# A change to a kernel

A Trainium2 kernel in raw Bass. Each change is traced through the code before it is run; then its result is given, and at the end why.

## The inputs

From the reference program:

~~~python
D_MODEL = 1024
BATCH = 1
SEQ = 512
DEPTH = 1
CHUNK = 64
N_META = 16
BLOCK = math.gcd(N_META, CHUNK)
N_MIXERS = 2
N_LAYERS_A = (DEPTH + N_MIXERS - 1) // N_MIXERS
N_LAYERS_B = DEPTH // N_MIXERS
EPS = 1e-6
D_FF = 2816
A_HEADS = 8
A_DK = D_MODEL // 2 // A_HEADS
A_DV = D_MODEL // A_HEADS
A_CONV = 4
A_QK = A_HEADS * A_DK
A_V = A_HEADS * A_DV
A_COLS = 2 * A_QK + 2 * A_V + 2 * A_HEADS
B_HEADS = 8
B_DK = 128
B_DV = D_MODEL // B_HEADS
B_F = B_HEADS * B_DK
B_I = B_HEADS * B_DV
B_COLS = 2 * B_F + 2 * B_I
MLA_HEADS = 8
Q_LORA_RANK = 256
KV_LORA_RANK = 128
QK_NOPE_DIM = 64
QK_ROPE_DIM = 32
V_HEAD_DIM = 64
MLA_SCALE = (QK_NOPE_DIM + QK_ROPE_DIM) ** -0.5
Q_BLOCK = 128
RET_HEADS = 8
RET_HEAD_DIM = 64
RET_CHUNK = 128
D_MIX = MLA_HEADS * V_HEAD_DIM + RET_HEADS * RET_HEAD_DIM
ROPE_THETA = 10000.0
D_IN = sum(IN_SIZES)
SPLIT_POINTS = tuple(int(s) for s in np.cumsum(IN_SIZES)[:-1])
_drawn_inputs = setup_inputs
def setup_inputs(seed=0):
    out = dict(first_inputs(seed))
    for name, value in second_inputs(seed + 1).items():
        if name != "x":
            out[name + "_2"] = value
    return out
def setup_inputs(seed=0):
    import zlib
    import numpy as np
    out = dict(_drawn_inputs(seed))
    spreads = {}
    factors = {'a_conv_b': 3.867,
     'ffn1_norm_2': 8.0,
     'mix_norm_2': 5.395,
     'q_norm_2': 8.0,
     'kv_norm_2': 8.0,
     'ffn2_norm_2': 23.261}
    for name, (base, spread) in spreads.items():
        noise = np.random.default_rng([zlib.crc32(name.encode()), seed]).standard_normal(out[name].shape)
        drawn = base * np.exp(spread * noise) if base else spread * noise
        out[name] = __import__('jax').numpy.asarray(drawn.astype(out[name].dtype))
    for name, factor in factors.items():
        out[name] = (out[name] * factor).astype(out[name].dtype)
    return out
~~~

## The kernel

This version passes the check below. Parts that the changes do not touch are left out, as marked.

~~~python
from contextlib import ExitStack
import numpy as np
import concourse.bass as bass
from concourse import mybir
F32 = mybir.dt.float32
F32R = mybir.dt.float32r
I32 = mybir.dt.int32
ACT = mybir.ActivationFunctionType
ALU = mybir.AluOpType
AX_X = mybir.AxisListType.X
P = 128
D = 1024
KD = D // P
META = 16
SEQ = 512
TOK = META + SEQ
HALF = TOK // 2
DFF = 2816
KF = DFF // P
EPS = 1e-6
CH = SEQ // P
HEADS = 8
# ... lines 23 to 33 left out
RET_DIM = 64
RET = HEADS * RET_DIM
ROPE_THETA = 10000.0
NCONV = 4
HID_IN_XLO = 6
NFAST = KF - NCONV
# ... lines 40 to 45 stand in the diff
VEC = {}
_n = 0
# ... lines 48 to 59 left out
def constants():
# ... lines 61 to 67 left out
    def swap(name, rows, half):
        for m in rows:
            first = (m % (2 * half)) < half
# ... lines 71 to 86 left out
def program(nc, dram, out, stop=99):
    ctx = ExitStack()
    def sb(name, shape, dt=F32):
        return ctx.enter_context(nc.sbuf_tensor(name, shape, dt))
    def region(tensors):
        with ExitStack() as r:
            return {n: r.enter_context(nc.sbuf_tensor(n, s, dt)) for n, s, dt in tensors}
# ... lines 94 to 97 left out
    def sems(stage, names):
        return {n: ctx.enter_context(nc.semaphore(f"{stage}_{n}")) for n in names}
    hT = sb("hT", [P, KD * TOK])
# ... lines 101 to 105 left out
    wa = sb("wa", [P, 2 * TOK])
    wb = sb("wb", [P, 2 * TOK])
    sq = sb("sq", [P, 2 * TOK])
    acc = sb("acc", [P, TOK])
    rbc = sb("rbc", [P, TOK])
    vec = sb("vec", [P, NVEC])
    ident = sb("ident", [P, P])
    ones = sb("ones", [P, P])
    eps = sb("eps", [P, 1])
    halfpi = sb("halfpi", [P, 1])
    cell = sb("cell", [P, 4])
    rcol = sb("rcol", [P, CH + 1])
    small = sb("small", [P, 32])
    gateb = sb("gateb", [HEADS, 2])
    with ExitStack() as r:
        ybuf = r.enter_context(nc.sbuf_tensor("ybuf", [P, KD * TOK], F32))
    xhi = sb("xhi", [P, KD * TOK], F32R)
# ... lines 123 to 127 left out
    xlo = sb("xlo", [P, KD * TOK], F32R)
# ... lines 129 to 131 left out
    sqbuf = t["sqbuf"]
    VA = A_DV + 1
    m1 = [("qkT", [P, KD * TOK], F32), ("v", [P, CH, HEADS, VA], F32), ("v_meta", [META, HEADS, VA], F32),
          ("y", [P, KD * TOK], F32), ("E", [P, HEADS * SEQ], F32), ("tri", [P, P], F32),
          ("pairs", [HEADS, HEADS // 2 * P], F32), ("cols", [P, 4 * CH * HEADS], F32), ("kw", [P, CH, P], F32),
          ("qd", [P, 2, SEQ], F32), ("C", [P, CH, VA], F32), ("fade", [P, CH], F32), ("dn", [P, 2, CH], F32),
          ("ytok", [P, 4, SEQ], F32)]
    m1r = region([(n + "_r", shape, F32R) for n, shape, _ in m1])
    m1 = region(m1)
# ... lines 141 to 156 left out
    ps = ctx.enter_context(nc.psum_tensor("ps", [P, 8, 512], F32))
    def cols(n):
        return (0, TOK) if n == TOK else (META, SEQ)
    def tile(buf, k, n, start=0):
# ... lines 161 to 166 stand in the diff
        if n == TOK:
            return [(ps[:, b + c, 0:HALF], HALF * c, HALF) for c in range(2)]
        return [(ps[:, b, :], META, SEQ)]
    def gain(name, k):
        return vec[:, VEC[name] + k:VEC[name] + k + 1]
    def kcols(w, c0, n, k0=0, kn=KD):
        return w[k0 * P:(k0 + kn) * P, c0:c0 + n].rearrange("(k p) n -> p k n", p=P)
    FFN_PIECES = [[8, 9, 10, 11, 12, 13, 14, 15], [18, 19, 20, 21, 16, 17], [0, 1, 2, 3, 4, 5, 6, 7]]
    DOWN_UNITS = [(m, q) for q in range(len(FFN_PIECES)) for m in range(2)]
    DOWN_UNITS += [(m, q) for m in range(2, KD) for q in range(len(FFN_PIECES))]
    HID_ORDER = [k for piece in FFN_PIECES for k in piece]
    NU_UP, NU_DOWN = 2 * KF, KD * len(FFN_PIECES)
    NU_FFN = NU_UP + NU_DOWN
# ... lines 180 to 197 left out
    FFNS = [
        dict(gate=f_in[0], gc=0, up=f_in[0], uc=DFF, down=f_out[0], n=TOK, norm=("norm_gains", 0), post=8),
        dict(gate=f_in[1], gc=0, up=f_in[1], uc=DFF, down=f_out[1], n=SEQ, norm=("norm_gains", 32), post=40),
        dict(gate=dram["ffn1_w_gate_2"][0], gc=0, up=dram["ffn1_w_up_2"][0], uc=0, down=dram["ffn1_w_down_2"][0],
             n=SEQ, norm=("ffn1_norm_2", 0), post=None),
        dict(gate=dram["ffn2_w_gate_2"][0], gc=0, up=dram["ffn2_w_up_2"][0], uc=0, down=dram["ffn2_w_down_2"][0],
             n=SEQ, norm=("ffn2_norm_2", 0), post=None),
    ]
    U_M1 = NU_FFN
# ... lines 207 to 218 left out
    hi_done, lo_done, unit_done = (ctx.enter_context(nc.semaphore(n)) for n in ("hi_done", "lo_done", "unit_done"))
    def slot_view(buf, u, a, n):
# ... lines 221 to 227 stand in the diff
                   hi_S4=("w_hi", 6), hi_S3=("w_hi", 7), hi_A22=("w_hi", 10), m1_kept=("kept", 1), m5_kept=("kept", 2),
                   u2_kept=("kept", 3), S1=("w_sum", 1), S2=("w_sum", 2), S4=("w_sum", 3), S3=("w_sum", 4),
# ... lines 230 to 232 left out
    norm_s, out_s = sems("norm", NORM), sems("out", OUTP)
    res_s = sems("res", ["t_ready", "h_ready"])
    ffn_s = sems("ffn", ["gate_scaled", "silu_done", "banks_free", "hid", "hid_hi", "hid_ready",
# ... lines 236 to 252 stand in the diff
                        "state_ready", "num_done", "den_ready", "scaled", "y_turned", "y_ready", "y_hi", "y_split"])
    a2 = sems("mix2", ["const", "pos", "decay", "raw_ready", "swapped", "swap_used", "roped", "angle", "trig",
# ... lines 255 to 260 left out
    fin_s = sems("fin", ["t_ready", "turned", "kept_act", "stored"])
    steps = {e: ctx.enter_context(nc.semaphore(f"{e}_step")) for e in ("dve", "act")}
# ... lines 263 to 267 left out
    def load_ffn(sp, i):
        f = FFNS[i]
        u0 = f["u0"]
# ... lines 271 to 287 left out
        for j, (m, q) in enumerate(DOWN_UNITS):
            piece = FFN_PIECES[q]
# ... lines 290 to 344 left out
    def pool_lo(pool, u0, u1):
        def lo(u, r=0):
            pool.wait_ge(hi_done, SLOTS * r + (u + 1))
            pool.tensor_tensor(wlo[:, u % SLOTS, :], raw[:, u % SLOTS, :], whi[:, u % SLOTS, :].bitcast(F32),
                               ALU.subtract).then_inc(lo_done, 1)
        whole = (u1 - u0) // SLOTS
        if whole > 0:
            with pool.Fori(0, whole) as r:
                for j in range(SLOTS):
                    lo(u0 + j, r)
        for u in range(u0 + whole * SLOTS, u1):
            lo(u)
    def pool_res(pool, i, n):
# ... lines 358 to 363 stand in the diff
        pool.tensor_tensor(dec, dec, dec_back, ALU.mult).then_inc(a2["dec_ready"], 1)
    def pool_queries(pool, m):
# ... lines 366 to 368 left out
        if m >= 2:
            pool.wait_ge(a2["out_done"], m - 1)
# ... lines 371 to 375 left out
        pool.tensor_tensor(x, x, m2["qdec"][:, 2 * m + 1:2 * m + 2, :].broadcast_to([P, CH, P]), ALU.mult) \
            .then_inc(a2["qb_ready"], 1)
# ... lines 378 to 384 stand in the diff
                .then_inc(sem, by)
# ... lines 386 to 405 left out
        return u0 + NU_UP
    def prog_gpsimd(pool):
        pool_lo(pool, 0, AHEAD)
# ... lines 409 to 419 stand in the diff
        pool_lo(pool, U_M2 + 11 + AHEAD, U_M2 + 16 + AHEAD)
# ... lines 421 to 440 left out
    def split_to(act, last):
        while cursor[0] <= min(last + AHEAD, UNITS - 1):
            split_hi(act, cursor[0])
            cursor[0] += 1
    def act_root(act, i):
        at, n = r_at[i], R_TOK.get(i, SEQ)
        c0 = 0 if n == TOK else 1
        act.wait_ge(r_s["sums"], at["sums"] + 1)
        act.activation(rcol[:, c0:], ps[:, 7, c0:CH + 1], ACT.Sqrt, scale=1.0 / D, bias=eps[:, :]) \
           .then_inc(r_s["root"], 1)
# ... lines 451 to 461 stand in the diff
            act.wait_ge(source, offset + k + 1)
            act.activation(tile(xhi, k, n), tile(hT, k, n), ACT.Copy, scale=gain(name, g0 + k)) \
               .then_inc(s["hi_ready"], 1)
            if squares:
                act.activation(tile(sqbuf, k, n), tile(hT, k, n), ACT.Square).then_inc(s["sq_ready"], 1)
    def act_ffn(act, i):
        f, s, n = FFNS[i], fast_s, FFNS[i]["n"]
        c_s, c_at, u0 = ffn_s, ffn_at[i], f["u0"]
# ... lines 470 to 474 left out
        def x_hi(names, ready, wanted):
            for name, count_ in zip(names, wanted):
                act.wait_ge(ready, count_)
                act.activation(x_operand(xop, name, 0, n), x_operand(xop_f, name, 1, n), ACT.Copy) \
                   .then_inc(c_s["x_hi"], 1)
# ... lines 480 to 591 left out
        cursor[0] = u0 + NU_UP + AHEAD + 1
    def split_to_conv(act, u0, last):
# ... lines 594 to 614 stand in the diff
            split_to(act, u0 + m)
            if m >= 1:
# ... lines 617 to 624 left out
        act.activation(gc, gc, ACT.Ln, bias=ones[0:HEADS, 0:1]).then_inc(s["softplus"], 1)
        split_to(act, u0 + 9)
        act.wait_ge(s["rows_ready"], 4)
        act.activation(gc, gc, ACT.Exp, scale=-1.0).then_inc(s["rows_exp"], 1)
# ... lines 629 to 635 left out
        def decays(h):
            act.wait_ge(s["bc_done"], h + 1)
            for c in range(CH):
                act.activation(e_tile(h)[:, c * P:(c + 1) * P], ps[:, BC_BANK[h], c * P:(c + 1) * P], ACT.Exp,
                               bias=m1["cols"][:, c * HEADS + h:c * HEADS + h + 1]).then_inc(s["E_ready"], 1)
# ... lines 641 to 668 left out
        s, u0 = a2, U_M2
# ... lines 670 to 748 left out
        act.activation(inv, inv, ACT.Exp, scale=-0.5).then_inc(a2["rroot"], 1)
# ... lines 750 to 759 left out
        s, u0 = a3, U_M2 + 20
# ... lines 761 to 815 left out
    def prog_scalar(act):
# ... lines 817 to 838 left out
        split_to(act, U_M1)
        act_root(act, N1)
        act.dma_start(m1["tri"][:, :], dram["const"][:, CONST["tri"]]).then_inc(a1["const"], 16)
# ... lines 842 to 855 stand in the diff
        act_out(act, 3, SEQ, True, FFNS[2]["u0"] + NU_UP, 3, norm=(4, "mix_norm_2"))
        act.dma_start(m2["RS"][:, 0, :].bitcast(I32), dram["positions_2"].broadcast_to([P, SEQ])) \
# ... lines 858 to 877 left out
        for c in range(CH):
            for j in range(2):
                g = 2 * c + j
                act.wait_ge(fin_s["turned"], g + 1)
                act.activation(fin["otok"][:, c, j * 512:(j + 1) * 512], ps[:, g % 4, :], ACT.Copy,
                               scale=rcol[:, c + 1:c + 2]) \
# ... lines 884 to 888 left out
    def e_tile(h, buf=None):
        return (m1["E"] if buf is None else buf)[:, h * SEQ:(h + 1) * SEQ]
    def y_part(h):
        at = h // 2 + 4 * (h % 2)
        return [m1r["qkT_r"][:, at * TOK:at * TOK + SEQ], e_tile(h, m1r["E_r"])]
# ... lines 894 to 900 left out
    def done(i, name, st):
        (r, c), (sem, at) = st, FAST_AT[name]
        step = FAST[sem]
        value = fast_at[i][sem] + step * c + at
# ... lines 905 to 908 left out
        at = (2 * (FFNS[i]["u0"] % SLOTS) + MULTS.index(name)) % (2 * SLOTS)
# ... lines 910 to 913 left out
        return dict(A11=g[:, 0:512], A12=g[:, 512:1024], A21=w[:, 0:512], A22=w[:, 512:1024])
# ... lines 915 to 924 left out
        first = x_offset("A11" if k < 4 else "A12", 1) + (k % 4) * h
        second = (x_offset("S2", 0) if k < 4 else x_offset("S4", 1)) + (k % 4) * h
        step = second - first
        return xop_f[:, first:first + 2 * step].rearrange("p (a n) -> p a n", a=2)[:, :, 0:h]
    def hid_hi_tile(k, n):
        o, w = cols(n)
        at = HID_ORDER.index(k) * TOK + o
        return xop[:, at:at + w]
    def hid_lo_tile(k, n):
        o, w = cols(n)
        if k >= HID_IN_XLO:
            return hid_r[:, k * TOK + o:k * TOK + o + w]
        at = (KF + k) * TOK + o
        return xop[:, at:at + w]
# ... lines 939 to 993 left out
    def pt_tile(u, j):
# ... lines 995 to 1000 stand in the diff
        v.wait_ge(s["root"], at["root"] + 1)
        v.reciprocal(rcol[:, c0:], rcol[:, c0:]).then_inc(s["recip"], 1)
    def r_ready(v, i):
        v.wait_ge(r_s["ready"], r_at[i]["ready"] + (2 if i in R_TOK else 1))
    def lo_of_x(v, i, k, n, name, g0):
        v.wait_ge(norm_s["hi_ready"], norm_at[i]["hi_ready"] + k + 1)
# ... lines 1007 to 1012 stand in the diff
                v.wait_ge(steps["dve"], count)
            step_count["dve"] += 1
            return v.tensor_tensor(tile(sqbuf, a, n), tile(sqbuf, a, n), tile(sqbuf, b, n), ALU.add) \
                    .then_inc(steps["dve"], 1)
        if k % 2 == 1:
            v.wait_ge(norm_s["sq_ready"], norm_at[i]["sq_ready"] + k + 1)
            add(k - 1, k)
        if k % 4 == 3:
            add(k - 3, k - 1, step_count["dve"])
        if k == KD - 1:
            v.wait_ge(steps["dve"], step_count["dve"])
            v.memset(cell[:, 0:1], 0.0).then_inc(norm_s["summed"], 1)
    def dve_norm(v, i, n, name, g0, squares=False):
# ... lines 1026 to 1029 left out
    def dve_ffn(v, i, rms, name, g0):
        f, s, n = FFNS[i], fast_s, FFNS[i]["n"]
        c_s, c_at, u0 = ffn_s, ffn_at[i], f["u0"]
# ... lines 1033 to 1049 left out
        def scaled():
            for k in range(KD):
                ins = v.scalar_tensor_tensor(out=x_halves(k, n), scalar=gain(name, g0 + k),
                                             in0=hT[:, k * TOK + o:(k + 1) * TOK].rearrange("p (a n) -> p a n", a=2),
                                             in1=(rbc[:, :] if n == TOK else ps[:, 6, :]).rearrange("p (a n) -> p a n", a=2),
                                             op0=ALU.mult, op1=ALU.mult)
                if k % 4 == 3:
                    ins.then_inc(c_s["x_ready"], 1)
        def differences():
            part = lambda name: x_operand(xop_f, name, 1, n)
# ... lines 1060 to 1102 left out
        def lo(st, name):
            v.wait_ge(*done(i, "hi_" + name, st))
            if name == "S2":
                v.wait_ge(*done(i, "S4", st))
            v.tensor_tensor(operand(wlo, i, name), ps[:, 7, :] if name == "S1" else operand(stage, i, name),
                            operand(whi, i, name).bitcast(F32), ALU.subtract).then_inc(s["w_lo_dve"], 1)
# ... lines 1109 to 1197 left out
    def free_ffn(v):
        v.memset(cell[:, 0:1], 0.0).then_inc(ffn_s["banks_free"], 2)
    def free_sums(v, n):
        v.memset(tile(sq, 1, n), 0.0).then_inc(out_s["acc_done"], 1)
        v.memset(tile(acc, 0, n), 0.0).then_inc(out_s["acc_done"], 1)
# ... lines 1203 to 1230 stand in the diff
            r_ready(v, rms)
            r0 = tile(rbc, 0, n)
        else:
            v.wait_ge(r_s["spread"], r_at[rms]["spread"] + 1)
            r0 = ps[:, 6, :]
        v.tensor_tensor(tile(wa, 0, n), tile(value, 0, n), r0, ALU.mult).then_inc(s["t_ready"], 1)
        v.wait_ge(s["t_ready"], at["t_ready"] + 1)
        v.tensor_tensor(tile(hT, 0, n), tile(hT, 0, n), tile(wa, 0, n), ALU.add).then_inc(s["h_ready"], 1)
        if n == SEQ:
            r_ready(v, rms)
        for k in range(1, KD + 2):
            if k < KD:
                if k >= 2:
                    v.wait_ge(s["h_ready"], at["h_ready"] + k - 1)
                v.tensor_tensor(tile(wa, k % 2, n), tile(value, k, n), tile(rbc, 0, n), ALU.mult).then_inc(s["t_ready"], 1)
            if k >= 2:
                lo_of_x(v, norm, k - 2, n, name, g0)
    def dve_mlstm(v):
        s, u0 = a1, U_M1
# ... lines 1250 to 1291 left out
        last = chunks(gb[:, META:TOK])[:, 0:CH - 1, P - 1:P].broadcast_to([HEADS, CH - 1, P])
# ... lines 1293 to 1379 left out
            v.tensor_tensor(out[:, :, 0:CH - 1], num[:, :, :, 0:A_DV], r.broadcast_to([P, 2, CH - 1, A_DV]), ALU.mult)              .then_inc(s["scaled"], 1)
            for i in range(2):
                v.tensor_scalar(out[:, i, CH - 1], ps[:, 5 * i, 0:A_DV], dn[:, i, CH - 1:], None, ALU.mult)                  .then_inc(s["scaled"], 1)
# ... lines 1383 to 1436 left out
        s, u0 = a2, U_M2
# ... lines 1438 to 1445 left out
        def angles(j, co, si, first=0, last=8):
# ... lines 1447 to 1598 left out
        s, u0 = a3, U_M2 + 20
# ... lines 1600 to 1683 left out
    def prog_vector(v):
# ... lines 1685 to 1687 left out
        v.tensor_copy(vec[:, 0:NGAINS], ps[:, 5, 0:NGAINS]).then_inc(init["h_ready"], 1)
# ... lines 1689 to 1693 left out
            v.tensor_copy(hv[:, k, META:TOK], ps[:, k % 4, :]).then_inc(init["h_ready"], 1)
        v.wait_ge(init["turned"], KD + 3)
        v.tensor_copy(vec[:, NGAINS:], ps[:, 5, NGAINS:NVEC]).then_inc(init["h_ready"], 1)
# ... lines 1697 to 1701 left out
        dve_out(v, 0, TOK, ybuf, NU_UP, 3, gains=(8, 0.5))
        dve_rms(v, R0)
        dve_res(v, 0, TOK, ybuf, R0, 1, "norm_gains", 16)
        for k in range(1, KD):
            sum_square(v, 1, k, TOK)
# ... lines 1707 to 1726 stand in the diff
        dve_out(v, 3, SEQ, hT, FFNS[2]["u0"] + NU_UP, 3, add=0.5, norm=(4, "mix_norm_2"))
        dve_rms(v, N4)
# ... lines 1729 to 1737 left out
        for k in range(KD):
            v.wait_ge(out_s["v_ready"], out_at[5]["v_ready"] + k + 3)
            v.tensor_scalar(fin["fin"][:, k, :], tile(hT, k, SEQ), gain("final_norm_2", k), None, ALU.mult) \
# ... lines 1741 to 1748 stand in the diff
            for o, x in zip(outs, rhs):
                ins = pe.matmul(o, lhs[l], x[r], start=first and n == 0, stop=last and n == 2)
            n += 1
        return ins
    def w_tile(u, k, n=P, c0=0, width=P):
        return [w[:, u % SLOTS, k * n + c0:k * n + c0 + width] for w in (whi, wlo)]
    def x_cols(k, o, w):
        return [x[:, k * TOK + o:k * TOK + o + w] for x in (xhi, xlo)]
    def project(pe, b, n, u, norm=None, width=P, wn=P, before_last=None):
# ... lines 1758 to 1766 left out
    def column_sums(pe, sources, n):
        chunks = ([(0, 0)] if n == TOK else []) + [(c + 1, META + c * P) for c in range(CH)]
        for c, o in chunks:
            for q, (buf, o0) in enumerate(sources):
                ins = pe.matmul(ps[:, 7, c:c + 1], buf[:, o0 + o:o0 + o + P], ones[:, 0:1], start=q == 0,
                                stop=q == len(sources) - 1, skip_group_check=True)
        ins.then_inc(r_s["sums"], 1)
    def sum_out(pe, i, n):
# ... lines 1775 to 1780 stand in the diff
    def first_tiles(pe, norm, n, banks, units):
        for k in range(KD):
            pe.wait_ge(norm_s["x_ready"], norm_at[norm]["x_ready"] + k + 1)
            for b, u in zip(banks, units):
                if k == 0:
                    pe.wait_ge(lo_done, u + 1)
# ... lines 1787 to 1790 left out
    def spread(pe, rms):
        pe.wait_ge(r_s["recip"], r_at[rms]["recip"] + 1)
        if rms in R_TOK:
            pe.transpose(ps[:, 7, 16:16 + META], rcol[0:META, 0:1].broadcast_to([META, P]), ident[0:META, 0:META])
        for c in range(CH):
            ins = pe.transpose(ps[:, 6, c * P:(c + 1) * P], rcol[:, c + 1:c + 2].broadcast_to([P, P]), ident[:, :])
        ins.then_inc(r_s["spread"], 1)
    def pe_ffn(pe, i, norm, rms, acc_of=None):
        f, s, at, n, u0 = FFNS[i], ffn_s, ffn_at[i], FFNS[i]["n"], FFNS[i]["u0"]
        def unit(r, b, g, between=None):
            u = u0 + 2 * b + g
            pe.wait_ge(lo_done, r * 4 + (u + 1))
            pe.wait_ge(s["banks_free"], at["banks_free"] + r * 2 + (b + 1))
            p = pieces((4 * g + 2 * b) if n == TOK else (2 * g + b), n)
            for k in range(KD):
                if between is not None:
                    between(k)
                ins = product(pe, [o for o, _, _ in p], w_tile(u, k), [x_cols(k, o, w) for _, o, w in p],
                              k == 0, k == KD - 1)
            ins.then_inc(unit_done, 1)
        def operand(k):
            pe.wait_ge(norm_s["x_ready"], norm_at[norm]["x_ready"] + k + 1)
        def sums(k):
            if k == (1 if n == TOK else KD - 2):
                sum_norm(pe, norm, n)
            if n == TOK and k == KD - 3:
                spread(pe, rms)
# ... lines 1818 to 1824 stand in the diff
            unit(0, 1, 0, spreading)
        else:
            pe.wait_ge(s["banks_free"], at["banks_free"] + 1)
            first_tiles(pe, norm, n, (0, 4) if n == TOK else (0, 2), (u0, u0 + 1))
# ... lines 1829 to 1835 stand in the diff
        pe_fast(pe, i)
        u0 += NU_UP
        v_at = out_at[[0, 2, 3, 5][i]]["v_ready"]
        def tile_of(m, k, u):
            p = pieces(4 * (m % 2) if n == TOK else 4 + m % 2, n)
            hids = [hid_hi_tile(k, n), hid_lo_tile(k, n)]
# ... lines 1842 to 1847 stand in the diff
                pe.wait_ge(lo_done, u0 + 2 * q + m + 1)
            for k in piece:
                pe.wait_ge(s["hid_ready"], at["hid_ready"] + HID_ORDER.index(k) + 1)
                for m in range(2):
# ... lines 1852 to 1864 stand in the diff
        def multiply(name, bank_, start):
            w = [operand(buf, i, name) for buf in (whi, wlo)]
            x = [x_operand(xop, name, low, n) for low in range(2)]
            pe.wait_ge(c_s["x_lo"], c_at["x_lo"] + MULTS.index(name) + 1)
            for k in range(4):
                for q, (l, r) in enumerate(((0, 0), (0, 1), (1, 0))):
                    ins = pe.matmul(ps[:, bank_, 0:h], w[l][:, k * P:(k + 1) * P], x[r][:, k * h:(k + 1) * h],
                                    start=start and k == 0 and q == 0, stop=k == 3 and q == 2, skip_group_check=True)
            return ins
        def m4(st):
            r, c = st
            last = r is None and c == NFAST - 1
# ... lines 1877 to 1886 left out
        def body(st):
            r, c = st
            a, b, d = acc_banks(c)
            first = r is None and c == 0
# ... lines 1891 to 1924 left out
    def pe_mlstm(pe):
        s, u0 = a1, U_M1
# ... lines 1927 to 2082 left out
        numerators(3)
        out_units(2, 4)
# ... lines 2085 to 2096 stand in the diff
            pe.wait_ge(s["raw_ready"], r + 4)
            if r >= 2:
# ... lines 2099 to 2106 left out
        for e in range(12):
# ... lines 2108 to 2110 left out
            ready = 4 if e == 0 else None
# ... lines 2112 to 2231 left out
        s, u0 = a3, U_M2 + 20
# ... lines 2233 to 2360 left out
    def prog_tensor(pe):
# ... lines 2362 to 2372 left out
        for k in range(KD):
            if k >= 4:
                pe.wait_ge(init["h_ready"], k - 2)
# ... lines 2376 to 2379 left out
        pe.transpose(ps[:, 5, 0:NVEC], vrows[:, :], ident[0:NVEC, 0:NVEC]).then_inc(init["turned"], 1)
        pe.wait_ge(init["const"], 32)
        pe_ffn(pe, 0, 0, N0)
        sum_out(pe, 0, TOK)
# ... lines 2384 to 2396 stand in the diff
        pe_ffn(pe, 3, 5, N5, 4)
        sum_out(pe, 5, SEQ)
        for c in range(CH):
            for j in range(2):
# ... lines 2401 to 2403 left out
                for k in range(4):
                    pe.wait_ge(fin_s["t_ready"], 4 * j + k + 1)
# ... lines 2406 to 2430 left out
    for name, value in inputs.items():
# ... lines 2432 to 2442 left out
~~~

## The check

Each version is built for the chip and then run in the instruction-level simulator with its race detector on. The run must end, and the outputs must be finite and agree with the reference within bounds. A version can fail by a data race, a semaphore race, a deadlock, NaN or inf, wrong values, a read of memory that it has not written, or a refusal by the build. The simulator fills memory that was never written with NaN and refuses most reads of bytes that still belong to an earlier tile.

## Change 1, to the kernel above

~~~diff
--- before.py
+++ after.py
@@ -40,6 +40,9 @@
 SLOTS = 4
 UNIT = 1024
 STARTED = 1
+SPLIT = {1: 3, 2: 1}
+LAG = 3
+HW = SEQ // 2
 AHEAD = SLOTS - 1
 VEC_ROWS = [("norm_gains", 48), ("ffn1_norm_2", 8), ("mix_norm_2", 8), ("ffn2_norm_2", 8), ("final_norm_2", 8),
             ("q_norm_2", 2), ("kv_norm_2", 1), ("a_conv_b", 8), ("a_conv_w", 32)]
@@ -161,6 +164,14 @@
         o, w = cols(n)
         ap = buf[:, bass.ds(k * TOK + o, w)]
         return ap.rearrange("p (a n) -> p a n", a=2) if n == TOK else ap
+    def half_tile(buf, k, half):
+        o = k * TOK + META + HW * half
+        return buf[:, o:o + HW]
+    def part(buf, k, n, half):
+        return tile(buf, k, n) if half is None else half_tile(buf, k, half)
+    def out_steps(i):
+        s = SPLIT.get(i, 0)
+        return [(j, None) for j in range(KD - s)] + [(j, half) for half in range(2) for j in range(KD - s, KD)][:2 * s]
     def bank(b, n, rows=P):
         return ps[0:rows, b:b + 2, 0:HALF] if n == TOK else ps[0:rows, b, :]
     def pieces(b, n):
@@ -221,7 +232,7 @@
         return buf[:, u % SLOTS, 0:a * n].rearrange("p (a n) -> p a n", a=a)
     init = sems("init", ["x0", "x1", "x2", "x3", "meta", "ident", "gains", "vecs", "const", "turned", "h_ready", "eps"])
     NORM = ["sq_ready", "summed", "hi_ready", "x_ready"]
-    OUTP = ["v_ready", "sq_ready", "acc_done"]
+    OUTP = ["v_ready", "sq_ready", "acc_done", "half_done"]
     FAST = dict(mult=7, w_hi=7, kept=3, w_sum=4, w_lo_dve=3, w_lo_pool=4, A21=1, silu=1, c22=1, gate=1)
     FAST_AT = dict(M1=("mult", 1), M5=("mult", 2), M6=("mult", 4), M2=("mult", 5), M3=("mult", 6), M7=("mult", 7),
                    M4=("mult", 10), hi_A11=("w_hi", 1), hi_S1=("w_hi", 2), hi_S2=("w_hi", 4), hi_A12=("w_hi", 5),
@@ -236,17 +247,24 @@
                          "x_ready", "x_diff", "x_hi", "x_lo"])
     fast_s = sems("fast", FAST)
     r_s = sems("rms", ["sums", "root", "recip", "spread", "ready"])
-    norm_at = [dict(sq_ready=KD * i, summed=i, hi_ready=KD * i, x_ready=KD * i) for i in range(6)]
-    out_at = [dict(v_ready=(KD + 2) * i, sq_ready=KD * i, acc_done=(KD + 2) * i) for i in range(6)]
-    res_at = [dict(t_ready=KD * i, h_ready=KD * i) for i in range(3)]
+    HALVED_NORM, HALVED_RES = (2, 3), (1, 2)
+    before_norm = [KD * (i + sum(j in HALVED_NORM for j in range(i))) for i in range(6)]
+    norm_at = [dict(sq_ready=KD * i, summed=i, hi_ready=before_norm[i], x_ready=before_norm[i]) for i in range(6)]
+    before_out = [sum(KD + SPLIT.get(j, 0) for j in range(i)) for i in range(6)]
+    out_at = [dict(v_ready=before_out[i] + 2 * i, sq_ready=before_out[i], acc_done=before_out[i] + 2 * i - sum(j in SPLIT for j in range(i)),
+                   half_done=before_out[i] - KD * i) for i in range(6)]
+    before_res = [KD * (i + sum(j in HALVED_RES for j in range(i))) for i in range(3)]
+    res_at = [dict(t_ready=before_res[i], h_ready=before_res[i]) for i in range(3)]
     ffn_at = [dict(gate_scaled=NCONV * i, silu_done=NCONV * i, banks_free=(NCONV + 2) * i, hid=KF * i, hid_hi=KF * i,
                    hid_ready=KF * i, x_ready=2 * i, x_diff=4 * i, x_hi=7 * i, x_lo=7 * i)
               for i in range(4)]
     fast_at = [{n: NFAST * step * i for n, step in FAST.items()} for i in range(4)]
     N0, R0, N1, R1, N2, R2, N3, N4, N5, N6 = range(10)
     R_TOK = {N0: TOK, R0: TOK, N1: TOK}
-    r_at = [dict(sums=i, root=i, recip=i, spread=i,
-                 ready=sum(2 if j in R_TOK else 1 for j in range(i))) for i in range(10)]
+    R_HALVED = (R1, R2)
+    before_r = [i + sum(j in R_HALVED for j in range(i)) for i in range(10)]
+    r_at = [dict(sums=before_r[i], root=before_r[i], recip=before_r[i], spread=before_r[i],
+                 ready=sum(2 if j in R_TOK else 0 if j in R_HALVED else 1 for j in range(i))) for i in range(10)]
     a1 = sems("mlstm", ["const", "z_ready", "conv_done", "qk_ready", "pad", "gates_read", "neg_abs", "softplus",
                         "rows_ready", "rows_exp", "v_ready", "rows_turned", "cols_ready", "bc_done", "E_ready", "E_masked",
                         "og_raw", "og_ready", "k_turned", "q_spread", "kd_ready", "qd_ready", "dots", "S_ready", "U_done",
@@ -358,6 +376,19 @@
         for k in range(1, KD):
             pool.wait_ge(res_s["t_ready"], res_at[i]["t_ready"] + k + 1)
             pool.tensor_tensor(tile(hT, k, n), tile(hT, k, n), tile(wa, k % 2, n), ALU.add).then_inc(res_s["h_ready"], 1)
+    def pool_res_half(pool, i, half, first, last):
+        at = KD * half
+        for k in range(first, last):
+            pool.wait_ge(res_s["t_ready"], res_at[i]["t_ready"] + at + k + 1)
+            h = half_tile(hT, k, half)
+            pool.tensor_tensor(h, h, half_tile(wa, k % 2, half), ALU.add).then_inc(res_s["h_ready"], 1)
+    def pool_transition(pool, i, u, u_next):
+        pool_lo(pool, u, u_next + 2)
+        pool_res_half(pool, i, 0, 1, 4)
+        pool_lo(pool, u_next + 2, u_next + 3)
+        pool_res_half(pool, i, 0, 4, KD)
+        pool_lo(pool, u_next + 3, u_next + 4)
+        pool_res_half(pool, i, 1, 1, KD)
     def pool_decays(pool):
         pool.wait_ge(a2["dec_exp"], 2 * HEADS)
         dec = m2["dec"][:, :, :]
@@ -378,7 +409,7 @@
     def pool_ffn(pool, i):
         f, s, n = FFNS[i], fast_s, FFNS[i]["n"]
         u0 = f["u0"]
-        pool_lo(pool, u0 + AHEAD, u0 + 2 * NCONV)
+        pool_lo(pool, u0 + (SLOTS if i in (1, 2) else AHEAD), u0 + 2 * NCONV)
         def lo(st, name, source, sem, by):
             pool.wait_ge(*done(i, "hi_" + name, st))
             pool.tensor_tensor(operand(wlo, i, name), source, operand(whi, i, name).bitcast(F32), ALU.subtract) \
@@ -409,11 +440,9 @@
         u = pool_ffn(pool, 0)
         pool_lo(pool, u, U_M1 + AHEAD)
         pool_res(pool, 0, TOK)
-        pool_lo(pool, U_M1 + AHEAD, FFNS[1]["u0"] + AHEAD)
-        pool_res(pool, 1, SEQ)
+        pool_transition(pool, 1, U_M1 + AHEAD, FFNS[1]["u0"])
         u = pool_ffn(pool, 1)
-        pool_lo(pool, u, FFNS[2]["u0"] + AHEAD)
-        pool_res(pool, 2, SEQ)
+        pool_transition(pool, 2, u, FFNS[2]["u0"])
         u = pool_ffn(pool, 2)
         pool_lo(pool, u, U_M2 + 11 + AHEAD)
         pool_decays(pool)
@@ -451,11 +480,14 @@
         if i == N6:
             return
         act.wait_ge(r_s["spread"], at["spread"] + 1)
-        if i in (R1, R2):
-            act.wait_ge(res_s["t_ready"], res_at[1 if i == R1 else 2]["t_ready"] + 1)
         act.activation(rbc[:, META:TOK], ps[:, 6, :], ACT.Copy).then_inc(r_s["ready"], 1)
         if n == TOK:
             act.activation(rbc[:, 0:META], ps[:, 7, 16:16 + META], ACT.Copy).then_inc(r_s["ready"], 1)
+    def act_root_half(act, i, half):
+        act.wait_ge(r_s["sums"], r_at[i]["sums"] + half + 1)
+        c = 1 + 2 * half
+        act.activation(rcol[:, c:c + 2], ps[:, 7, c:c + 2], ACT.Sqrt, scale=1.0 / D, bias=eps[:, :]) \
+           .then_inc(r_s["root"], 1)
     def act_norm(act, i, n, source, offset, squares, name, g0):
         s, at = norm_s, norm_at[i]
         for k in range(KD):
@@ -594,21 +626,56 @@
         split_to(act, min(u0 + last, u0 + 2 * NCONV - 1 - AHEAD))
     def out_done(j, per):
         return 6 if per == 3 and j < 2 else per * (j + 1)
+    def act_out_step(act, i, n, add, u0, per, norm, p):
+        s, at = out_s, out_at[i]
+        j, half = out_steps(i)[p]
+        act.wait_ge(s["acc_done"], at["acc_done"] + p + (1 if p > KD else 2))
+        if add:
+            act.wait_ge(s["v_ready"], at["v_ready"] + p + 3)
+            value = tile(hT, j, n)
+        else:
+            if half == 0:
+                act.wait_ge(s["half_done"], at["half_done"] + j - KD + SPLIT[i] + 1)
+            else:
+                act.wait_ge(unit_done, STARTED + u0 + out_done(j, per))
+            value = out_bank(i, p, n, half)
+        act.activation(part(sq, j % 2, n, half), value, ACT.Square).then_inc(s["sq_ready"], 1)
+        if norm is not None:
+            act.activation(tile(xhi, j, n), value, ACT.Copy, scale=gain(norm[1], j)).then_inc(norm_s["hi_ready"], 1)
     def act_out(act, i, n, add, u0, per, norm=None):
-        s, at = out_s, out_at[i]
         split_to(act, u0 - 1)
-        for j in range(KD):
-            split_to(act, u0 + max(per * (j + 1) - 1, 5 if per == 3 else 0))
-            act.wait_ge(s["acc_done"], at["acc_done"] + j + 2)
-            if add:
-                act.wait_ge(s["v_ready"], at["v_ready"] + j + 3)
-                value = tile(hT, j, n)
-            else:
-                act.wait_ge(unit_done, STARTED + u0 + out_done(j, per))
-                value = out_bank(i, j % 4, n)
-            act.activation(tile(sq, j % 2, n), value, ACT.Square).then_inc(s["sq_ready"], 1)
-            if norm is not None:
-                act.activation(tile(xhi, j, n), value, ACT.Copy, scale=gain(norm[1], j)).then_inc(norm_s["hi_ready"], 1)
+        for p in range(KD):
+            j, half = out_steps(i)[p]
+            if half is None:
+                split_to(act, u0 + max(per * (j + 1) - 1, 5 if per == 3 else 0))
+            else:
+                split_to(act, u0 + per * (KD - SPLIT[i]))
+            act_out_step(act, i, n, add, u0, per, norm, p)
+    def act_transition(act, i, u0, per, rms, norm, name, g0):
+        s, u_next, res = norm_s, u0 + per * KD, res_at[i]["h_ready"]
+        def x_hi(k, half):
+            act.wait_ge(res_s["h_ready"], res + KD * half + k + 1)
+            act.activation(half_tile(xhi, k, half), half_tile(hT, k, half), ACT.Copy, scale=gain(name, g0 + k)) \
+               .then_inc(s["hi_ready"], 1)
+        last = KD + SPLIT[i] - 1
+        act_root_half(act, rms, 0)
+        for q in range(2):
+            if q < SPLIT[i] - 1:
+                act_out_step(act, i, SEQ, False, u0, per, None, KD + q)
+            split_to(act, u_next + 1 + q - AHEAD)
+        x_hi(0, 0)
+        x_hi(1, 0)
+        act_out_step(act, i, SEQ, False, u0, per, None, last)
+        x_hi(2, 0)
+        x_hi(3, 0)
+        act_root_half(act, rms, 1)
+        x_hi(4, 0)
+        split_to(act, u_next + 3 - AHEAD)
+        for k in range(5, KD):
+            x_hi(k, 0)
+        for k in range(KD):
+            x_hi(k, 1)
+            act.activation(tile(sqbuf, k, SEQ), tile(hT, k, SEQ), ACT.Square).then_inc(s["sq_ready"], 1)
     def act_mlstm(act):
         s, u0 = a1, U_M1
         for m in range(8):
@@ -842,14 +909,12 @@
         act.dma_start(m1["pairs"][:, :], dram["const"][0:HEADS, CONST["pairs"]]).then_inc(a1["const"], 16)
         act_mlstm(act)
         act_out(act, 1, SEQ, False, U_M1 + 25, 1)
-        act_root(act, R1)
-        act_norm(act, 2, SEQ, res_s["h_ready"], res_at[1]["h_ready"], True, "norm_gains", 32)
+        act_transition(act, 1, U_M1 + 25, 1, R1, 2, "norm_gains", 32)
         split_to(act, FFNS[1]["u0"])
         act_root(act, N2)
         act_ffn(act, 1)
         act_out(act, 2, SEQ, False, FFNS[1]["u0"] + NU_UP, 3)
-        act_root(act, R2)
-        act_norm(act, 3, SEQ, res_s["h_ready"], res_at[2]["h_ready"], True, "ffn1_norm_2", 0)
+        act_transition(act, 2, FFNS[1]["u0"] + NU_UP, 3, R2, 3, "ffn1_norm_2", 0)
         split_to(act, FFNS[2]["u0"])
         act_root(act, N3)
         act_ffn(act, 2)
@@ -995,6 +1060,7 @@
         return m3["PT"][:, u % 2, j * SEQ:(j + 1) * SEQ]
     def sums_of(g):
         return m3["sums"][:, g, :].rearrange("p (c j) -> p c j", j=QUAD)
+    SPREAD_BANK = (6, 5)
     def dve_rms(v, i):
         s, at, n = r_s, r_at[i], R_TOK.get(i, SEQ)
         c0 = 0 if n == TOK else 1
@@ -1007,6 +1073,11 @@
         v.scalar_tensor_tensor(out=tile(xlo, k, n), in0=tile(hT, k, n), scalar=gain(name, g0 + k),
                                in1=tile(xhi, k, n).bitcast(F32), op0=ALU.mult, op1=ALU.subtract) \
          .then_inc(norm_s["x_ready"], 1)
+    def pair_squares(v, i, pairs):
+        for k in range(0, 2 * pairs, 2):
+            v.wait_ge(norm_s["sq_ready"], norm_at[i]["sq_ready"] + k + 2)
+            ins = v.tensor_tensor(tile(sqbuf, k, SEQ), tile(sqbuf, k, SEQ), tile(sqbuf, k + 1, SEQ), ALU.add)
+        ins.then_inc(norm_s["summed"], 1)
     def sum_square(v, i, k, n):
         def add(a, b, *needs):
             for count in needs:
@@ -1203,28 +1274,73 @@
     def free_out(v, i, n):
         free_sums(v, n)
         v.memset(cell[:, 2:3], 0.0).then_inc(out_s["v_ready"], 2)
+    def dve_out_step(v, i, n, value, u0, per, gains, add, norm, p):
+        s, at = out_s, out_at[i]
+        j, half = out_steps(i)[p]
+        if p != KD:
+            last_half = out_steps(i)[p - 1][1] if p > 0 else None
+            if at["sq_ready"] + p > 0:
+                v.wait_ge(s["sq_ready"], at["sq_ready"] + p)
+            v.wait_ge(s["acc_done"], at["acc_done"] + p + (1 if p > KD else 2))
+            a = part(acc, 0, n, last_half)
+            v.tensor_tensor(a, a, part(sq, (j + 1) % 2, n, last_half), ALU.add).then_inc(s["acc_done"], 1)
+        if add is None:
+            v.wait_ge(s["sq_ready"], at["sq_ready"] + p + 1)
+            g0, factor = gains
+            ins = v.tensor_scalar(part(value, j, n, half), out_bank(i, p, n, half), gain("norm_gains", g0 + j), factor,
+                                  ALU.mult, ALU.mult)
+            ins.then_inc(s["v_ready"], 1)
+        else:
+            v.wait_ge(unit_done, STARTED + u0 + out_done(j, per))
+            v.scalar_tensor_tensor(out=tile(value, j, n), in0=out_bank(i, j, n), scalar=add,
+                                   in1=tile(value, j, n), op0=ALU.mult, op1=ALU.add).then_inc(s["v_ready"], 1)
+        if norm is not None:
+            v.wait_ge(norm_s["hi_ready"], norm_at[norm[0]]["hi_ready"] + j + 1)
+            v.scalar_tensor_tensor(out=tile(xlo, j, n), in0=tile(value, j, n), scalar=gain(norm[1], j),
+                                   in1=tile(xhi, j, n).bitcast(F32), op0=ALU.mult, op1=ALU.subtract) \
+             .then_inc(norm_s["x_ready"], 1)
     def dve_out(v, i, n, value, u0, per, gains=None, add=None, norm=None):
-        s, at = out_s, out_at[i]
-        for j in range(KD):
-            if at["sq_ready"] + j > 0:
-                v.wait_ge(s["sq_ready"], at["sq_ready"] + j)
-            v.wait_ge(s["acc_done"], at["acc_done"] + j + 2)
-            v.tensor_tensor(tile(acc, 0, n), tile(acc, 0, n), tile(sq, (j + 1) % 2, n), ALU.add) \
-             .then_inc(s["acc_done"], 1)
-            if add is None:
-                v.wait_ge(s["sq_ready"], at["sq_ready"] + j + 1)
-                g0, factor = gains
-                v.tensor_scalar(tile(value, j, n), out_bank(i, j, n), gain("norm_gains", g0 + j), factor,
-                                ALU.mult, ALU.mult).then_inc(s["v_ready"], 1)
-            else:
-                v.wait_ge(unit_done, STARTED + u0 + out_done(j, per))
-                v.scalar_tensor_tensor(out=tile(value, j, n), in0=out_bank(i, j, n), scalar=add,
-                                       in1=tile(value, j, n), op0=ALU.mult, op1=ALU.add).then_inc(s["v_ready"], 1)
-            if norm is not None:
-                v.wait_ge(norm_s["hi_ready"], norm_at[norm[0]]["hi_ready"] + j + 1)
-                v.scalar_tensor_tensor(out=tile(xlo, j, n), in0=tile(value, j, n), scalar=gain(norm[1], j),
-                                       in1=tile(xhi, j, n).bitcast(F32), op0=ALU.mult, op1=ALU.subtract) \
-                 .then_inc(norm_s["x_ready"], 1)
+        for p in range(KD):
+            dve_out_step(v, i, n, value, u0, per, gains, add, norm, p)
+    def dve_recips(v, i, half):
+        c = 1 + 2 * half
+        v.wait_ge(r_s["root"], r_at[i]["root"] + half + 1)
+        v.reciprocal(rcol[:, c:c + 2], rcol[:, c:c + 2]).then_inc(r_s["recip"], 1)
+    def dve_transition(v, i, value, u0, per, gains, rms, norm, name, g0):
+        s, at = res_s, res_at[i]
+        def scaled(k, half):
+            if k == 0:
+                v.wait_ge(r_s["spread"], r_at[rms]["spread"] + half + 1)
+            if k >= 2:
+                v.wait_ge(s["h_ready"], at["h_ready"] + KD * half + k - 1)
+            v.tensor_tensor(half_tile(wa, k % 2, half), half_tile(value, k, half), ps[:, SPREAD_BANK[half], 0:HW], ALU.mult) \
+             .then_inc(s["t_ready"], 1)
+        def lo(k, half):
+            v.wait_ge(norm_s["hi_ready"], norm_at[norm]["hi_ready"] + KD * half + k + 1)
+            v.scalar_tensor_tensor(out=half_tile(xlo, k, half), in0=half_tile(hT, k, half), scalar=gain(name, g0 + k),
+                                   in1=half_tile(xhi, k, half).bitcast(F32), op0=ALU.mult, op1=ALU.subtract) \
+             .then_inc(norm_s["x_ready"], 1)
+        def step(p):
+            dve_out_step(v, i, SEQ, value, u0, per, gains, None, None, p)
+        first = KD + SPLIT[i] - 1
+        dve_recips(v, rms, 0)
+        for half in range(2):
+            scaled(0, half)
+            v.wait_ge(s["t_ready"], at["t_ready"] + KD * half + 1)
+            h = half_tile(hT, 0, half)
+            v.tensor_tensor(h, h, half_tile(wa, 0, half), ALU.add).then_inc(s["h_ready"], 1)
+            for k in range(1, KD + 2):
+                if k < KD:
+                    scaled(k, half)
+                if half == 0 and SPLIT[i] == 3 and k in (2, 4):
+                    step(KD + k // 2 - 1)
+                if half == 0 and k == 5:
+                    step(first)
+                if half == 0 and k == 6:
+                    dve_recips(v, rms, 1)
+                if k >= 2:
+                    lo(k - 2, half)
+        pair_squares(v, norm, 3)
     def dve_res(v, i, n, value, rms, norm, name, g0):
         s, at = res_s, res_at[i]
         if n == TOK:
@@ -1707,20 +1823,14 @@
         dve_rms(v, N1)
         dve_mlstm(v)
         dve_out(v, 1, SEQ, m1["y"], U_M1 + 25, 1, gains=(24, 1.0))
-        dve_rms(v, R1)
+        dve_transition(v, 1, m1["y"], U_M1 + 25, 1, (24, 1.0), R1, 2, "norm_gains", 32)
         free_ffn(v)
-        dve_res(v, 1, SEQ, m1["y"], R1, 2, "norm_gains", 32)
-        for k in range(1, KD):
-            sum_square(v, 2, k, SEQ)
         dve_rms(v, N2)
         dve_ffn(v, 1, N2, "norm_gains", 32)
         free_sums(v, SEQ)
         dve_out(v, 2, SEQ, ybuf, FFNS[1]["u0"] + NU_UP, 3, gains=(40, 0.5))
-        dve_rms(v, R2)
+        dve_transition(v, 2, ybuf, FFNS[1]["u0"] + NU_UP, 3, (40, 0.5), R2, 3, "ffn1_norm_2", 0)
         free_ffn(v)
-        dve_res(v, 2, SEQ, ybuf, R2, 3, "ffn1_norm_2", 0)
-        for k in range(1, KD):
-            sum_square(v, 3, k, SEQ)
         dve_rms(v, N3)
         dve_ffn(v, 2, N3, "ffn1_norm_2", 0)
         free_sums(v, SEQ)
@@ -1741,8 +1851,10 @@
              .then_inc(fin_s["t_ready"], 1)
         dve_rms(v, N6)
     NORM_OF_FFN = [0, 2, 3, 5]
-    def out_bank(i, j, n):
-        return bank(4 * (j % 2) if n == TOK else j % 2 + {1: 2, 4: 0}.get(i, 4), n)
+    def out_bank(i, p, n, half=None):
+        if half is not None:
+            return ps[:, 4 + p % 2, 0:HW]
+        return bank(4 * (p % 2) if n == TOK else p % 2 + {1: 2 if p < 2 else 4, 4: 0}.get(i, 4), n)
     def product(pe, outs, lhs, rhs, first, last):
         n = 0
         for l, r in ((0, 0), (0, 1), (1, 0)):
@@ -1775,6 +1887,57 @@
         pe.wait_ge(out_s["acc_done"], out_at[i]["acc_done"] + KD + 2)
         pe.wait_ge(out_s["sq_ready"], out_at[i]["sq_ready"] + KD)
         column_sums(pe, [(acc, 0), (sq, (KD - 1) % 2 * TOK)], n)
+    def sum_half(pe, i, half):
+        steps, c0 = KD + half * SPLIT[i], 2 * half
+        last = (KD - 1) % 2 * TOK
+        pe.wait_ge(out_s["acc_done"], out_at[i]["acc_done"] + KD + 2 + half * (SPLIT[i] - 1))
+        pe.wait_ge(out_s["sq_ready"], out_at[i]["sq_ready"] + steps)
+        for q, (buf, o) in enumerate(((acc, 0), (sq, last))):
+            for c in (c0, c0 + 1):
+                ins = pe.matmul(ps[:, 7, c + 1:c + 2], buf[:, o + META + c * P:o + META + (c + 1) * P], ones[:, 0:1],
+                                start=q == 0 and c == c0, stop=q == 1, skip_group_check=True)
+        ins.then_inc(r_s["sums"], 1)
+    def spread_half(pe, rms, half):
+        pe.wait_ge(r_s["recip"], r_at[rms]["recip"] + half + 1)
+        for c in range(2):
+            j = 2 * half + c + 1
+            ins = pe.transpose(ps[:, SPREAD_BANK[half], c * P:(c + 1) * P], rcol[:, j:j + 1].broadcast_to([P, P]), ident[:, :])
+        ins.then_inc(r_s["spread"], 1)
+    def first_halves(pe, i, rms, norm, banks, units):
+        at = norm_at[norm]["x_ready"]
+        def multiply(b, u, k, half):
+            pe.wait_ge(norm_s["x_ready"], at + KD * half + k + 1)
+            w, x = w_tile(u, k), x_cols(k, META + HW * half, HW)
+            for q, (l, r) in enumerate(((0, 0), (0, 1), (1, 0))):
+                ins = pe.matmul(ps[:, b, HW * half:HW * (half + 1)], w[l], x[r], start=half == 0 and k == 0 and q == 0,
+                                stop=k == KD - 1 and q == 2, skip_group_check=True)
+            return ins
+        for k in range(KD + LAG):
+            for b, u, lag in zip(banks, units, (0, 0, LAG)):
+                if k == lag:
+                    pe.wait_ge(lo_done, u + 1)
+                if lag <= k < KD + lag:
+                    multiply(b, u, k - lag, 0)
+            if k == 1:
+                sum_half(pe, i, 1)
+            if k == 3:
+                spread_half(pe, rms, 1)
+        for k in range(KD):
+            for b, u in zip(banks, units):
+                ins = multiply(b, u, k, 1)
+                if k == KD - 1:
+                    ins.then_inc(unit_done, 1)
+    def sum_squares(pe, i, part):
+        if part == 0:
+            pe.wait_ge(norm_s["summed"], norm_at[i]["summed"] + 1)
+        else:
+            pe.wait_ge(norm_s["sq_ready"], norm_at[i]["sq_ready"] + KD)
+        for k in ((0, 2, 4), (6, 7))[part]:
+            for c in range(CH):
+                ins = pe.matmul(ps[:, 7, c + 1:c + 2], sqbuf[:, k * TOK + META + c * P:k * TOK + META + (c + 1) * P],
+                                ones[:, 0:1], start=k == 0 and c == 0, stop=k == KD - 1, skip_group_check=True)
+        if part == 1:
+            ins.then_inc(r_s["sums"], 1)
     def sum_norm(pe, i, n):
         pe.wait_ge(norm_s["summed"], norm_at[i]["summed"] + 1)
         column_sums(pe, [(sqbuf, 0), (sqbuf, 4 * TOK)], n)
@@ -1818,7 +1981,15 @@
         def spreading(k):
             if n == SEQ and k == 1:
                 spread(pe, rms)
-        if acc_of is not None:
+        def halved(k):
+            if k in (1, 2):
+                sum_squares(pe, norm, k - 1)
+            if k == 6:
+                spread(pe, rms)
+        if norm in HALVED_NORM:
+            pe.wait_ge(s["banks_free"], at["banks_free"])
+            first_halves(pe, i, R1 if i == 1 else R2, norm, (0, 2, 1), (u0, u0 + 1, u0 + 2))
+        elif acc_of is not None:
             sum_out(pe, acc_of, n)
             unit(0, 0, 0, operand)
             unit(0, 0, 1)
@@ -1829,7 +2000,7 @@
             unit(0, 1, 0, sums)
         if n == TOK:
             pe.wait_ge(r_s["ready"], r_at[rms]["ready"] + 2)
-        unit(0, 1, 1, spreading if acc_of is None else None)
+        unit(0, 1, 1, halved if norm in HALVED_NORM else spreading if acc_of is None else None)
         for q in range(2, NCONV):
             for g in range(2):
                 unit(q // 2, q % 2, g)
@@ -1842,6 +2013,24 @@
             o0 = cols(n)[0]
             return product(pe, [o for o, _, _ in p], w_tile(u, k - min(FFN_PIECES[q])),
                            [[x[:, o - o0:o - o0 + w] for x in hids] for _, o, w in p], k == HID_ORDER[0], k == HID_ORDER[-1])
+        def half_of_tile(half):
+            pe.wait_ge(out_s["v_ready"], v_at + KD + half)
+            for q, piece in enumerate(FFN_PIECES):
+                u = u0 + NU_DOWN - len(FFN_PIECES) + q
+                if half == 0:
+                    pe.wait_ge(lo_done, u + 1)
+                for k in piece:
+                    hids = [x[:, HW * half:HW * (half + 1)] for x in (hid_hi_tile(k, n), hid_lo_tile(k, n))]
+                    ins = product(pe, [ps[:, 4 + (KD - 1 + half) % 2, 0:HW]], w_tile(u, k - min(piece)), [hids],
+                                  k == HID_ORDER[0], k == HID_ORDER[-1])
+                    if half == 1 and k == FFN_PIECES[0][2]:
+                        sum_half(pe, 2, 0)
+                    if half == 1 and k == FFN_PIECES[0][6]:
+                        spread_half(pe, R2, 0)
+                if half == 1:
+                    ins.then_inc(unit_done, 1)
+            if half == 0:
+                ins.then_inc(out_s["half_done"], 1)
         pe.wait_ge(out_s["v_ready"], v_at + 2)
         for q, piece in enumerate(FFN_PIECES):
             for m in range(2):
@@ -1852,13 +2041,17 @@
                     ins = tile_of(m, k, u0 + 2 * q + m)
                     if k == piece[-1]:
                         ins.then_inc(unit_done, 1)
-        for j in range(6, NU_DOWN):
+        whole = NU_DOWN - (len(FFN_PIECES) if i == 1 else 0)
+        for j in range(6, whole):
             m, q = DOWN_UNITS[j]
             pe.wait_ge(out_s["v_ready"], v_at + m + 1)
             pe.wait_ge(lo_done, u0 + j + 1)
             for k in FFN_PIECES[q]:
                 ins = tile_of(m, k, u0 + j)
             ins.then_inc(unit_done, 1)
+        if i == 1:
+            for half in range(2):
+                half_of_tile(half)
     def pe_fast(pe, i):
         f, s, n = FFNS[i], fast_s, FFNS[i]["n"]
         c_s, c_at, h = ffn_s, ffn_at[i], half_of(n)
@@ -2085,12 +2278,23 @@
         for h in (6, 7):
             turn(h)
         out_units(4, KD)
-        for m in range(2, KD):
-            pe.wait_ge(out_s["v_ready"], out_at[1]["v_ready"] + m + 1)
-            pe.wait_ge(lo_done, u0 + 25 + m + 1)
+        for p in range(2, KD + SPLIT[1]):
+            m, half = out_steps(1)[p]
+            pe.wait_ge(out_s["v_ready"], out_at[1]["v_ready"] + p + 1)
+            if half != 1:
+                pe.wait_ge(lo_done, u0 + 25 + m + 1)
+            at = slice(0, SEQ) if half is None else slice(HW * half, HW * (half + 1))
             for k in range(KD):
-                ins = product(pe, [ps[:, 2 + m % 2, :]], w_tile(u0 + 25 + m, k), [y_part(k)], k == 0, k == KD - 1)
-            ins.then_inc(unit_done, 1)
+                ins = product(pe, [out_bank(1, p, SEQ, half)], w_tile(u0 + 25 + m, k), [[y[:, at] for y in y_part(k)]],
+                              k == 0, k == KD - 1)
+                if p == KD and k == 2:
+                    sum_half(pe, 1, 0)
+                if p == KD and k == KD - 2:
+                    spread_half(pe, R1, 0)
+            if half == 0:
+                ins.then_inc(out_s["half_done"], 1)
+            else:
+                ins.then_inc(unit_done, 1)
     def pe_mix2(pe):
         s, u0 = a2, U_M2
         def swap(r):
@@ -2384,13 +2588,7 @@
         spread(pe, R0)
         pe.wait_ge(r_s["ready"], r_at[R0]["ready"] + 2)
         pe_mlstm(pe)
-        sum_out(pe, 1, SEQ)
-        spread(pe, R1)
-        pe.wait_ge(r_s["ready"], r_at[R1]["ready"] + 1)
         pe_ffn(pe, 1, 2, N2)
-        sum_out(pe, 2, SEQ)
-        spread(pe, R2)
-        pe.wait_ge(r_s["ready"], r_at[R2]["ready"] + 1)
         pe_ffn(pe, 2, 3, N3)
         pe_mix2(pe)
         pe_mla(pe)
~~~

### Trace

1. Hunks in order.
 - Constants SPLIT, LAG, HW=256, and helpers half_tile, part, out_steps.
 - Semaphore half_done, and new bases for out, norm, res and rms.
 - Pool: pool_res_half and pool_transition; pool_ffn starts at u0+SLOTS for i 1, 2.
 - ACT: act_root loses the t_ready wait; act_root_half, act_out_step and act_transition added.
 - DVE: pair_squares, dve_out_step, dve_recips, dve_transition.
 - out_bank: banks 4/5 for i=1 from p=2, halves on 4+p%2.
 - PE: sum_half (bank 7), spread_half (banks 6, 5), first_halves (banks 0, 2, 1), sum_squares, half_of_tile, new pe_mlstm tail. sum_out, spread and the ready waits are removed for R1, R2.

2. Step lists. `out_steps(1)` has 11 entries: j 0..4 whole, (5,0),(6,0),(7,0),(5,1),(6,1),(7,1). `out_steps(2)` has 9: 0..6 whole, (7,0),(7,1). Others have 8, since `[:0]` is empty. before_out is 0, 8, 19, 28. Out 1 gives v_ready 2+11=13 and acc_done 2+10=12 (p=8 has no add); the bases grow by 13 and by 10+3-1=12. Out 2 gives 11 and 10; the bases agree. half_done grows 3, then 1; base 3 for i=2 agrees.

3. Are all squares summed once for i=1? p=5 adds tile 0 whole (`last_half` None), p=6 adds tile 1 half 0, p=7 adds tile 0 half 0. Step 7 leaves j=7 half 0 in sq tile 1. p=8 skips the add, and its square goes to tile 1 half 1. p=9 adds that, p=10 adds tile 0 half 1, and j=7 half 1 stays in tile 1. sum_half 0 waits acc_done +10 and sq_ready +8; half 1 waits +12 and +11. Each half gets acc plus the last square, eight terms. For i=2 the waits are 10/8 and 10/9, also right.

4. Can ACT overwrite sq early? p=10 writes tile 1 half 1 after acc_done +11, which is the add of p=9 that read it. p=9 waits +10 and writes tile 0 half 1, last read by the add of p=5. PE's half-0 sum reads tile 1 half 0 only. Same-engine adds on acc are separated by the acc_done wait.

5. Out banks. PE p waits `v_ready + p + 1`, so DVE steps 0..p-2 are done and bank 4+p%2 is empty. Bank 4 at p=2 needs DVE step 0, which follows all of the mLSTM work on DVE and, by sq_ready, on ACT. half_of_tile waits v_at+8 for bank 5 (step 5 done) and v_at+9 for bank 4 (step 6 done). ACT and DVE reads of one bank are ordered by `sq_ready + p + 1`.

6. Does the i=1 handoff deadlock? PE p=8 does sum_half 0 at k=2; ACT's step 7 has half_done 3. ACT does root 0, DVE reciprocates, PE spreads at k=6, and unit_done reaches u0+6. ACT then takes steps 8 and 9. PE p=10 needs DVE step 8, which DVE issues at k=2 before `lo(0)`. ACT step 10 needs acc_done +11, from DVE step 9 at k=4, ahead of `lo(2)`. DVE step 10 at k=5 needs only ACT's step 10. PE's sum_half 1 follows operands 0 and 1, which ACT and DVE give earlier. Root 1 comes after x_hi(3,0), the reciprocal at k=6, and spread_half 1 at k==3 needs x_ready 4 only. No cycle.

7. Weight slots. The half steps call split_to(u0+5), reaching unit 8, whose slot held unit 4, finished. Units 5, 6, 7 stay through half 1. ACT's q=0 split needs p=8 done, q=1 needs p=9, the last needs p=10. Pool takes u_next+1, then +2 between residual parts, then +3; ACT splits each before waiting on the residual that follows. pool_ffn resumes at u0+4, so no unit is repeated. For i=2 the first pieces of half 1 release units 21 and 22 in the same way.

8. Could h_ready be met by the wrong engine? DVE adds k=0 of half 1 while pool adds half 0. Before that DVE runs lo(7,0), waiting hi_ready +8; ACT's x_hi(7,0) waited h_ready +8, so all pool adds are in. Pool's half 1 waits t_ready +10, behind the DVE add. That closes the mixed count.

9. Residual scratch. Half 1 of wa is separate memory; k≥2 waits `KD * half + k - 1`, so the add that read this tile is complete.

10. Early xhi and xlo writes at i=2. ybuf is released before xhi is allocated, so they may share bytes. x_hi(k,0) writes half 0 of tile k after its residual was formed, and half 1 is untouched. The placement of xop against xlo is left out; HID_IN_XLO hints that hid tiles lie there. Only lo(0,0) and lo(1,0) can precede the last unit_done, since x_hi(2,0) follows the last out step. They write half-0 columns, while PE's half 1 reads `HW:2*HW` of each tile, columns META+256 on. With whole-tile placement they are disjoint, and half-0 reads ended earlier. No overlap follows from printed lines.

11. Bank 7. sum_half 1 starts after sq_ready of the last step, which ACT issues after root 0, and ScalarE is strict FIFO. The Trainium skill (PSUM page) says `first_mm` clears bits of the bank and not data, so half-0 sums survive; the second column finds a clear bit and overwrites, then q=1 adds.

12. first_halves. start fires only at half 0, k 0, q 0, clearing the whole bank; half 1's columns find clear bits and overwrite once, then add. Banks 0, 2, 1 match units u0, +1, +2 under `2*g+b`; unit_done increments in that order. Unit 3 uses bank 3 after banks_free +2, given by free_ffn after the transition. Bank 0..2 readers of the earlier stage precede the out steps.

13. Spread banks. Bank 5 is written after recip 2, which follows DVE step 9 or step 7 that read it. Bank 6 gets the N2 spread after DVE has finished scaling. rcol columns are 1,2 and 3,4.

14. Norm sums. pair_squares joins 0+1, 2+3, 4+5 after sq_ready up to 6; sum_squares takes 0, 2, 4, then 6, 7 after sq_ready 8, accumulating under one start. summed moves by one per norm. hi_ready and x_ready move 16, matching before_norm. R1 uses sums 4 and 5, N2 waits 6. ready has no entry for R1, R2, and nothing increments or waits it there.

15. Operands: scaled reads one PSUM and one SBUF tensor; pool touches SBUF only; GpSimd sees no PSUM. All legal.

16. No fault was found. The riskiest access is xlo written during the last down pieces, closed by the half-column split and by x_hi(2,0) following the last unit_done wait. What remains is hidden placement. The forecast is a pass.

Verdict before the run: it passes the check (chance of passing: 84 in 100).

### Result

The version passed the check. It also gave the right result on a Trainium2 chip.

## Why change 1 passed

A near version deadlocked:

~~~text
DeadlockException: Deadlock detected!
simulate(): machine quiescent with 27 timeline(s) still parked — deadlock:
  core 0 I-10314: parked on SemWait { wait: SyncWait { sync_type: semaphore, id: 122, ant_name: Some("norm_x_ready"), wait_mode: sem_ge_imm, wait_value: Some(17), wait_reg: None }, receive_overhead_ns: 29 }
  core 0 I-2140: parked on SemWait { wait: SyncWait { sync_type: semaphore, id: 125, ant_name: Some("out_acc_done"), wait_mode: sem_ge_imm, wait_value: Some(21), wait_reg: None }, receive_overhead_ns: 4 }
[cut]
~~~

From that version to this one:

~~~diff
--- before.py
+++ after.py
@@ -252,5 +252,5 @@
     norm_at = [dict(sq_ready=KD * i, summed=i, hi_ready=before_norm[i], x_ready=before_norm[i]) for i in range(6)]
     before_out = [sum(KD + SPLIT.get(j, 0) for j in range(i)) for i in range(6)]
-    out_at = [dict(v_ready=before_out[i] + 2 * i, sq_ready=before_out[i], acc_done=before_out[i] + 2 * i,
+    out_at = [dict(v_ready=before_out[i] + 2 * i, sq_ready=before_out[i], acc_done=before_out[i] + 2 * i - sum(j in SPLIT for j in range(i)),
                    half_done=before_out[i] - KD * i) for i in range(6)]
     before_res = [KD * (i + sum(j in HALVED_RES for j in range(i))) for i in range(3)]
@@ -630,5 +630,5 @@
         s, at = out_s, out_at[i]
         j, half = out_steps(i)[p]
-        act.wait_ge(s["acc_done"], at["acc_done"] + p + 2)
+        act.wait_ge(s["acc_done"], at["acc_done"] + p + (1 if p > KD else 2))
         if add:
             act.wait_ge(s["v_ready"], at["v_ready"] + p + 3)
@@ -1282,5 +1282,5 @@
             if at["sq_ready"] + p > 0:
                 v.wait_ge(s["sq_ready"], at["sq_ready"] + p)
-            v.wait_ge(s["acc_done"], at["acc_done"] + p + 2)
+            v.wait_ge(s["acc_done"], at["acc_done"] + p + (1 if p > KD else 2))
             a = part(acc, 0, n, last_half)
             v.tensor_tensor(a, a, part(sq, (j + 1) % 2, n, last_half), ALU.add).then_inc(s["acc_done"], 1)
~~~

The tightest place is the skipped add. `if p != KD:` makes step 8 leave `acc_done` alone, so every later step of the same output must wait one lower, and so must every later stage's base.

For output 1 the base is 10. `free_sums` adds 2 and steps 0 to 7 add 8, so 20 is the most available before step 9. This version waits `p + (1 if p > KD else 2)`, which gives 10+9+1=20. The add of step 9 then makes 21, which step 10 awaits. The near version's `p + 2` asks for 10+9+2=21, and 21 comes only from the add of step 9 itself, behind that same wait. The message shows this: `out_acc_done` parked at 21. ACT's step 9 has the same target and reaches it first: in `act_transition` it stands before `x_hi(0, 0)`, while DVE calls `step(9)` at k=4, after `lo(0, 0)` at k=2, which needs that operand. So the code's order makes I-2140 the ACT wait, with DVE held at `lo(0, 0)`; DVE's own wait for 21 would have blocked it later.

`norm_x_ready` at 17 is base 16 plus 1, the first operand awaited in `first_halves`; likely PE, starved because the transition stopped.

The term `- sum(j in SPLIT for j in range(i))` keeps output 2's base at 22, the real total. The near version's 23 would likely block next (not run). The rule, that a wait cannot exceed the increments reachable before it, comes from the code and is confirmed by the message.

The trace in hindsight. The forecast was right. Steps 2 and 4 decided it: 12 increments for output 1 with "p=8 has no add", and "p=9 waits +10", which is exactly what is available.

Step 6 is false in "needs x_ready 4 only". At k=3 PE also waits `lo_done` for u0+2, and `spread_half` waits `recip`. Both are supplied, so no cycle follows.

Step 12 is false in "Banks 0..2 readers of the earlier stage precede the out steps". `out_bank(1, 0, ...)` is bank 2, read by out step 0; PE's later `v_ready` waits cover it.

Step 10 rested on left-out placement of xop and xlo. The simulator pass finds no conflict there in its run, and the chip run gave the right result.

To carry over. When a loop is split so that one step skips an increment, recount what is reachable before each later wait on that semaphore, and recount the base of every following stage.
